# A change to a kernel

A Trainium2 kernel in raw Bass. Each change is traced through the code before it is run; then its result is given, and at the end why.

## The inputs

From the reference program:

~~~python
D_MODEL = 1024
BATCH = 1
SEQ = 256
DEPTH = 2
ATT_HEADS = 8
ATT_HEAD_DIM = 64
ATT_W = ATT_HEADS * ATT_HEAD_DIM
Q_BLOCK = 128
SSM_GROUP = 16
SSM_GROUPS = 16
SSM_W = SSM_GROUP * SSM_GROUPS
SSM_STATE = 64
DT_MIN = 1e-3
DT_MAX = 1e-1
CONV_W = 256
CONV_K = 31
N_BRANCH = 3
D_FF = 2816
N_EXPERTS = 8
TOP_K = 2
D_FF_EXPERT = 3584
N_DENSE = (DEPTH + 1) // 2
N_MOE = DEPTH // 2
EPS = 1e-6
Q_END = ATT_W
K_END = 2 * ATT_W
V_END = 3 * ATT_W
F_END = V_END + ATT_HEADS
U_END = F_END + SSM_W
C_END = U_END + 2 * CONV_W
N_IN = C_END + N_BRANCH * D_MODEL
SPLITS = [Q_END, K_END, V_END, F_END, U_END, C_END]
kernel_name = "gated_parallel_fox_s5_conformer_moe_trunk"
~~~

The reference program's inputs, by name, type and shape:

~~~text
x: float32 [1, 256, 1024]
g_mix: float32 [2, 1024]
w_in: float32 [2, 1024, 5384]
b_in: float32 [2, 5384]
ssm_a_re: float32 [2, 16, 64]
ssm_a_im: float32 [2, 16, 64]
ssm_log_dt: float32 [2, 16]
ssm_b_re: float32 [2, 16, 64, 16]
ssm_b_im: float32 [2, 16, 64, 16]
ssm_c_re: float32 [2, 16, 16, 64]
ssm_c_im: float32 [2, 16, 16, 64]
ssm_d: float32 [2, 16, 16]
ssm_w_glu: float32 [2, 256, 512]
conv_w: float32 [2, 31, 256]
conv_b: float32 [2, 256]
conv_ln_g: float32 [2, 256]
conv_ln_b: float32 [2, 256]
w_att_out: float32 [2, 512, 1024]
w_ssm_out: float32 [2, 256, 1024]
w_conv_out: float32 [2, 256, 1024]
w_o: float32 [2, 1024, 1024]
g_ffn: float32 [2, 1024]
ffn_w_gate: float32 [1, 1024, 2816]
ffn_w_up: float32 [1, 1024, 2816]
ffn_w_down: float32 [1, 2816, 1024]
moe_w_router: float32 [1, 1024, 8]
moe_b_router: float32 [1, 8]
moe_w_gate: float32 [1, 8, 1024, 3584]
moe_w_up: float32 [1, 8, 1024, 3584]
moe_w_down: float32 [1, 8, 3584, 1024]
g_final: float32 [1024]
~~~

## The kernel

This version passes the check below. Parts that the changes do not touch are left out, as marked.

~~~python
from contextlib import ExitStack
import concourse.bass as bass
from concourse import mybir
P = 128
F32 = mybir.dt.float32
U32 = mybir.dt.uint32
ALU = mybir.AluOpType
ACT = mybir.ActivationFunctionType
AX_X = mybir.AxisListType.X
EPS = 1e-6
MASKED = -1e30
TWO_PI = 6.283185307179586
# ... lines 13 to 16 left out
RING = 4
EXPERT_RING = 7
SLOT = 4096
MIX_LOADS = 16
def hybrid_trunk(nc, t, out):
    DEPTH, D, N_IN = t["w_in"].shape
    T = t["x"].shape[1]
    KT, TT = D // P, T // P
    G, S, GH = t["ssm_b_re"].shape[1:]
    H = (N_IN - 3 * D - G * GH - 2 * t["conv_w"].shape[2]) // (3 * 64 + 1)
    DH = 64
    AW = H * DH
# ... lines 29 to 33 left out
    DFF = t["ffn_w_gate"].shape[2]
    NE, _, DFE = t["moe_w_gate"].shape[1:]
    NJ = G * S // P
    HJ = NJ // 2
    PAD = CK - 1
    assert (D, T, AW, G * GH, CW, NJ) == (1024, 256, 512, 256, 256, 8) and DEPTH == 2
    ctx = ExitStack()
    with ctx:
        def sb(name, shape, dt=F32):
            return ctx.enter_context(nc.sbuf_tensor(name, shape, dt))
# ... lines 44 to 47 left out
        phase = arena[:, at:at + 2 * HJ * T].rearrange("p (c j t) -> p c j t", c=2, t=T)
        at += 2 * HJ * T
        state = arena[:, at:at + 2 * HJ * T].rearrange("p (c j t) -> p c j t", c=2, t=T)
        at += 2 * HJ * T
        rot_tmp = arena[:, at:at + 1024].rearrange("p (c j t) -> p c j t", c=2, t=T)
        at += 1024
        back_flat = arena[:, at:at + 1024]
        back_tmp = back_flat.rearrange("p (c j t) -> p c j t", c=2, t=T)
        at += 1024
        assert at <= EXPERT_RING * SLOT
        def slot(s, k, n, first=0):
            return arena[:, s * SLOT + first:s * SLOT + first + k * n].rearrange("p (k n) -> p k n", n=n)
        x_sb = sb("x_sb", [P, TT, D])
        hn = sb("hn", [P, TT, D])
        merged = hn[:].rearrange("p a (b t) -> p (a b) t", t=T)
        mat_src = hn[:].rearrange("p a (b n) -> p (a b) n", n=512)
        hT = sb("hT", [P, KT, T])
        qT = sb("qT", [P, AW // P, T])
        k_pad = sb("k_pad", [P, H, T])
        v_sb = sb("v_sb", [P, TT, AW])
        f_left = sb("f_left", [P, T])
        f_right = sb("f_right", [P, 4, T])
        f_sum = sb("f_sum", [64, T])
        probs = sb("probs", [P, 4, 384])
        probsT = sb("probsT", [P, 4, 384])
        attT = sb("attT", [P, AW // P, T])
        uT = sb("uT", [P, 2, T])
        conv_in = sb("conv_in", [P, 2, PAD + T])
        conv_acc = sb("conv_acc", [P, 2, T])
        conv_sig = sb("conv_sig", [P, 2, T])
        ssm_z = uT
        ssm_g = sb("ssm_g", [P, 2, T])
        ssm_sig = ssm_g
        b_mat = sb("b_mat", [P, 2, HJ, P])
# ... lines 82 to 87 stand in the diff
        ones_row = sb("ones_row", [1, P])
        b_mask = sb("b_mask", [P, HJ * 8])
        c_mask = sb("c_mask", [P, 2, 8])
        f_scale = sb("f_scale", [64, H + 1])
        f_shift = sb("f_shift", [64, H + 1])
        NROW = 30 + 12 + 8 + 8 + 8 + CK * CW // P
        rows = back_flat[:, 512:512 + DEPTH * P].rearrange("p (l n) -> p l n", l=DEPTH)
        cols = sb("cols", [P, DEPTH, NROW])
# ... lines 96 to 100 left out
        b_raw = sb("b_raw", [P, 2, DEPTH, NJ, GH])
        b_bar = sb("b_bar", [P, 2, NJ, GH])
        b_tmp = back_flat[:, 0:2 * NJ * GH].rearrange("p (c j h) -> p c j h", c=2, j=NJ)
        c_raw = sb("c_raw", [P, 2, DEPTH, 2, S])
        wf = sb("wf", [P, KT, 64])
        bf = sb("bf", [64, DEPTH])
        w_router = sb("w_router", [P, KT, NE])
        b_router = sb("b_router", [1, NE])
        g_final = qT[:].rearrange("p a t -> p (a t)")
        fz = rot_tmp[0:64, 0]
        SC = DEPTH * NJ
        sm = sb("sm", [P, 14, SC])
        rot_pow = sb("rot_pow", [P, 2, 8, SC])
        st = sb("st", [P, 5, 3, TT])
        att_max = sb("att_max", [P, 2, 4])
        att_sum = sb("att_sum", [P, 2, 4])
        att_rs = sb("att_rs", [P, 2, 4])
        ln_r = rot_tmp[:, 0, 0]
        logits = sb("logits", [P, TT, NE])
        top = sb("top", [P, TT, 8])
        top_at = sb("top_at", [P, TT, 8], U32)
# ... lines 122 to 128 stand in the diff
            return bank[b][:, :].rearrange("p (a t) -> p a t", a=2)
        BI = 0
        QK = 30
        GM, GF = 42, 50
        SD, CB, LG, LB = 58, 60, 62, 64
        CWC = 66
        def sems(names):
            return {n: ctx.enter_context(nc.semaphore(n)) for n in names.split()}
        slot_full = [ctx.enter_context(nc.semaphore(f"slot_full{i}")) for i in range(RING)]
        expert_full = [ctx.enter_context(nc.semaphore(f"expert_full{i}")) for i in range(EXPERT_RING)]
        g = sems("x_in rows_in states_in mats_in side_in gain_in final_in out_done "
# ... lines 140 to 146 stand in the diff
                   pe_s=8, dve_max=2, act_exp=16, dve_p=4, pe_pt=8, act_pt=8, pe_att=4, dve_att=8,
                   dve_conv=2, pe_ln=2, dve_ln=4, act_ln=1, act_conv=2, pe_out=12, dve_merge=4, pe_wo=2, dve_wo=4,
                   act_ss=2, dve_rv=1, act_sd=1, dve_hn=1, act_hn=1, pe_tr=4, dve_ht=4, act_ht=4)
        S_ = sems(" ".join(PER))
        loads, used_at = [], []
        def k_tiles(w):
            return w.rearrange("(k p) n -> p k n", p=P)
        def load(used, *parts):
            s = len(loads) % RING
            loads.append([(slot(s, src.shape[1], src.shape[2], first), src) for src, first in parts])
            used_at.append(used)
        FF_CH = [(c, min(512, DFF - c)) for c in range(0, DFF, 512)]
        mix_at, ffn_at = [], None
        for l in range(DEPTH):
# ... lines 161 to 164 left out
            for n, (a, b) in enumerate(((0, AW), (AW, V_AT), (V_AT, F_AT), (U_AT, C_AT), (C_AT, G_AT))):
                load(used("pe_proj", (2, 4, 6, 8, 10)[n]), (k_tiles(w[:, a:b]), 0))
            for n, c in enumerate(range(G_AT, N_IN, 512)):
# ... lines 168 to 170 left out
            load(used("pe_out", 12), (k_tiles(t["w_ssm_out"][l]), 0), (k_tiles(t["w_conv_out"][l]), 2 * D))
            load(used("pe_wo", 1), (k_tiles(t["w_o"][l, 0:512]), 0))
            load(used("pe_wo", 2), (k_tiles(t["w_o"][l, 512:D]), 0))
            assert len(loads) == mix_at[l] + MIX_LOADS
            if l == 0:
                ffn_at = len(loads)
                for n, (c, w_) in enumerate(FF_CH):
                    tiles = (c + w_) // P
                    load((g["gate_used"], n + 1), (k_tiles(t["ffn_w_gate"][0][:, c:c + w_]), 0))
                    load((g["ffn_up_done"], tiles), (k_tiles(t["ffn_w_up"][0][:, c:c + w_]), 0))
                    load((g["ffn_down_done"], tiles), (k_tiles(t["ffn_w_down"][0][c:c + w_, :]), 0))
        N_LOADS = len(loads)
        full_at, count = [], [0] * RING
        for n, parts in enumerate(loads):
            count[n % RING] += 16 * len(parts)
            full_at.append(count[n % RING])
        last_in_slot = [max(n for n in range(N_LOADS) if n % RING == s) for s in range(RING)]
        E_CH = DFE // 512
        E_LOADS = 3 * E_CH
# ... lines 190 to 196 stand in the diff
            sp.dma_start(x_sb[:], t["x"][0].rearrange("(a p) d -> p a d", p=P)).then_inc(g["x_in"], 16)
            for n, parts in enumerate(loads):
                if n >= RING:
# ... lines 200 to 227 stand in the diff
        @block.gpsimd
        def _(pool):
            done = [0]
            def link(ins):
                done[0] += 1
                ins.then_inc(g["pool_order"], 1)
                pool.wait_ge(g["pool_order"], done[0])
            def const(ins):
                ins.then_inc(g["pool_const"], 1)
            link(pool.memset(ident[:], 0.0))
            const(pool.affine_select(out=ident[:], in_=ident[:], compare_op=ALU.not_equal, fill=1.0, base=0,
                                     pattern=[[-1, P]], channel_multiplier=1))
            link(pool.memset(causal[:], 0.0))
            const(pool.affine_select(out=causal[:], in_=causal[:], compare_op=ALU.is_ge, fill=MASKED, base=0,
                                     pattern=[[-1, P]], channel_multiplier=1))
            link(pool.memset(c_mask[:, 0, :], 1.0))
            link(pool.affine_select(out=c_mask[:, 0, :], in_=c_mask[:, 0, :], compare_op=ALU.is_ge, fill=0.0, base=0,
                                    pattern=[[-GH, 8]], channel_multiplier=1))
            link(pool.affine_select(out=c_mask[:, 0, :], in_=c_mask[:, 0, :], compare_op=ALU.is_ge, fill=0.0,
                                    base=GH - 1, pattern=[[GH, 8]], channel_multiplier=-1))
            link(pool.tensor_scalar(c_mask[:, 1, :], c_mask[:, 0, :], -1.0, None, ALU.mult))
            link(pool.memset(b_mask[:], 0.0))
            link(pool.memset(b_mask[0:64, 0:3 * 10 + 1:10], 1.0))
            link(pool.memset(b_mask[64:P, 1:3 * 10 + 2:10], 1.0))
            link(pool.memset(f_scale[:], 0.0))
            link(pool.memset(f_shift[:], 0.0))
            link(pool.memset(f_scale[0:H, H:H + 1], 8.0))
            link(pool.memset(f_shift[32:32 + H, H:H + 1], 1.0))
            link(pool.affine_select(out=f_scale[:, 0:H], in_=f_scale[:, 0:H], compare_op=ALU.not_equal, fill=-8.0,
                                    base=-32, pattern=[[-1, H]], channel_multiplier=1))
            const(pool.affine_select(out=f_shift[:, 0:H], in_=f_shift[:, 0:H], compare_op=ALU.not_equal, fill=1.0,
                                     base=0, pattern=[[-1, H]], channel_multiplier=1))
            link(pool.memset(k_pad[:], 0.0))
            link(pool.memset(conv_in[:], 0.0))
            const(pool.iota(e_iota[:], [[1, NE]], base=0, channel_multiplier=0,
                            allow_small_or_imprecise_dtypes=True))
            pool.wait_ge(g["dve_const"], 2)
            def forget_weights(l):
                for at_ in (0, 32):
                    pool.dma_start(wf[:, :, at_:at_ + H], k_tiles(t["w_in"][l][:, F_AT:U_AT])).then_inc(g["side_in"], 16)
# ... lines 268 to 272 left out
            for l in range(DEPTH):
# ... lines 274 to 288 left out
                for half in range(2):
# ... lines 290 to 310 left out
                    link(pool.memset(cs[:, :, 0:1], 1.0))
                    link(pool.memset(sn[:, :, 0:1], 0.0))
                    w, n = 1, 0
                    while w < T:
                        zj = j0 + half * HJ
                        z_re, z_im = (rot_pow[:, c, n, zj:zj + HJ].rearrange("p (j o) -> p j o", o=1)
                                      .to_broadcast([P, HJ, w]) for c in range(2))
                        tmp = [back_tmp.rearrange("p c j t -> p (c j t)")[:, a * HJ * w:(a + 1) * HJ * w]
                               .rearrange("p (j t) -> p j t", t=w) for a in range(2)]
                        link(pool.tensor_tensor(tmp[0], cs[:, :, 0:w], z_re, ALU.mult))
                        link(pool.tensor_tensor(tmp[1], sn[:, :, 0:w], z_im, ALU.mult))
                        link(pool.tensor_tensor(cs[:, :, w:2 * w], tmp[0], tmp[1], ALU.subtract))
                        link(pool.tensor_tensor(tmp[0], cs[:, :, 0:w], z_im, ALU.mult))
                        link(pool.tensor_tensor(tmp[1], sn[:, :, 0:w], z_re, ALU.mult))
                        last = pool.tensor_tensor(sn[:, :, w:2 * w], tmp[0], tmp[1], ALU.add)
                        w, n = 2 * w, n + 1
                        if w < T:
                            link(last)
                        else:
                            last.then_inc(S_["pool_phase"], 1)
                            pool.wait_ge(S_["pool_phase"], l * PER["pool_phase"] + half + 1)
                    for q in range(2):
# ... lines 333 to 335 left out
                        c_, s_ = (phase[:, c, 2 * q:2 * q + 2] for c in range(2))
                        ta, tb = back_tmp[:, 0], back_tmp[:, 1]
                        link(pool.tensor_tensor(ta, y_im, s_, ALU.mult))
                        link(pool.tensor_tensor(tb, y_re, s_, ALU.mult))
                        link(pool.tensor_tensor(y_re, y_re, c_, ALU.mult))
                        link(pool.tensor_tensor(y_im, y_im, c_, ALU.mult))
                        link(pool.tensor_tensor(y_re, y_re, ta, ALU.subtract))
# ... lines 343 to 348 stand in the diff
            for l in range(DEPTH):
                def row_load(at, src):
                    act.dma_start(rows[at:at + src.shape[0], l, :], src).then_inc(g["rows_in"], 16)
                row_load(BI, t["b_in"][l, U_AT:N_IN].rearrange("(r n) -> r n", n=P))
                row_load(QK, t["b_in"][l, 0:F_AT].rearrange("(r n) -> r n", n=P))
                row_load(GM, t["g_mix"][l].rearrange("(r n) -> r n", n=P))
                row_load(GF, t["g_ffn"][l].rearrange("(r n) -> r n", n=P))
# ... lines 356 to 363 left out
            for l in range(DEPTH):
                for c, (b, cc) in enumerate((("ssm_b_re", "ssm_c_re"), ("ssm_b_im", "ssm_c_im"))):
                    act.dma_start(b_raw[:, c, l], t[b][l].rearrange("(j a) s h -> (a s) j h", a=2)).then_inc(g["mats_in"], 16)
                    act.dma_start(c_raw[:, c, l], t[cc][l].rearrange("(i a) h s -> (a h) i s", i=2)).then_inc(g["mats_in"], 16)
            for l in range(DEPTH):
                act.wait_ge(g["pe_params"], l + 1)
                act.activation(cols[:, l], bank[7 - l][:, 0:NROW], ACT.Copy).then_inc(g["act_params"], 1)
# ... lines 371 to 376 left out
            def norm(m, gain):
                if m == 0:
                    act.wait_ge(g["x_in"], 16)
                else:
                    act.wait_ge(g["acc_read"] if m % 2 == 0 else S_["dve_wo"], {1: 4, 2: 4, 3: 8, 4: 4 + 4 * NE}[m])
                for a in range(TT):
                    act.activation(hn[:, a], x_sb[:, a], ACT.Square, accum_out=st[:, m, 0, a:a + 1]).then_inc(S_["act_ss"], 1)
# ... lines 384 to 386 left out
                act.activation(hn[:, 1], x_sb[:, 1], ACT.Copy, scale=st[:, m, 2, 1:2]).then_inc(S_["act_hn"], 1)
# ... lines 388 to 390 left out
                for b in (2, 3):
                    act.wait_ge(S_["pe_tr"], m * PER["pe_tr"] + b + 1)
                    for a in range(2):
                        k = 2 * b + a
                        act.activation(hT[:, k], halves(b)[:, a], ACT.Copy,
                                       scale=cols[:, m // 2, gain + k:gain + k + 1]).then_inc(S_["act_ht"], 1)
            def gate_sigmoids(l, first, last):
                for n in range(first, last):
                    act.wait_ge(S_["pe_gate"], l * PER["pe_gate"] + n + 1)
                    for a in range(2):
                        i = 2 * n + a
                        act.activation(gates[:, i], halves(6 + n % 2)[:, a], ACT.Sigmoid,
                                       bias=cols[:, l, BI + 6 + i:BI + 7 + i]).then_inc(S_["act_gate"], 1)
            def mats(l, half):
                for n in range(4):
# ... lines 406 to 411 left out
                    act.activation(dst, bank[n][:, :], ACT.Copy).then_inc(S_["act_mats"], 1)
# ... lines 413 to 422 left out
            def probs_out(l, grp):
                for h in range(4):
# ... lines 425 to 427 left out
                    act.activation(probsT[:, h], bank[h][:, 0:384], ACT.Copy).then_inc(S_["act_pt"], 1)
            for l in range(DEPTH):
                norm(2 * l, GM)
                for b in range(4):
                    act.wait_ge(S_["pe_proj"], l * PER["pe_proj"] + b + 1)
                    for a in range(2):
                        j = 2 * (b % 2) + a
                        src = halves(4 + b)[:, a]
                        if b < 2:
                            act.activation(qT[:, j], src, ACT.Identity,
                                           bias=cols[:, l, QK + j:QK + j + 1]).then_inc(S_["act_qk"], 1)
                        else:
                            if b == 2 and a == 0:
                                act.wait_ge(g["pool_const"], 4)
                            for o in range(2):
                                r = slice(64 * o, 64 * o + 64)
                                act.activation(k_pad[r, 2 * j + o], src[r], ACT.Identity,
                                               bias=cols[r, l, QK + 4 + j:QK + 5 + j]).then_inc(S_["act_qk"], 1)
# ... lines 446 to 450 left out
                for a in range(2):
                    act.activation(conv_sig[:, a], halves(5)[:, a], ACT.Sigmoid,
                                   bias=cols[:, l, BI + 4 + a:BI + 5 + a]).then_inc(S_["act_cg"], 1)
# ... lines 454 to 466 left out
                for a in range(2):
                    act.activation(conv_sig[:, a], conv_acc[:, a], ACT.Silu, scale=cols[:, l, LG + a:LG + a + 1],
                                   bias=cols[:, l, LB + a:LB + a + 1]).then_inc(S_["act_conv"], 1)
# ... lines 470 to 472 left out
                act.activation(ssm_sig[:], halves(5)[:, :], ACT.Sigmoid).then_inc(S_["act_glu"], 1)
                norm(2 * l + 1, GF)
                if l == 0:
                    for f in range(N_FF):
                        act.wait_ge(g["ffn_up_done"], f + 1)
                        if f >= 2:
                            act.wait_ge(g["ffn_hidden"], f - 1)
                        act.activation(silu_g[:, f % 2], halves(4 + f % 4)[:, 0], ACT.Silu).then_inc(g["ffn_act_silu"], 1)
# ... lines 481 to 492 stand in the diff
            counts = {}
            def step(ins, sem=g["dve_order"]):
                counts[id(sem)] = counts.get(id(sem), 0) + 1
                ins.then_inc(sem, 1)
                dve.wait_ge(sem, counts[id(sem)])
            step(dve.memset(wf[:], 0.0), g["dve_const"])
            step(dve.memset(bf[:], 0.0), g["dve_const"])
# ... lines 500 to 505 left out
            step(dve.tensor_copy(ldt_row[:].rearrange("r (a s) -> r a s", a=2),
                                 ldt[:].rearrange("r (a o) -> r a o", o=1).to_broadcast([16, 2, S])), g["dve_const"])
            dve.wait_ge(g["pe_params"], 3)
            step(dve.tensor_copy(scol[:], bank[5][:, 0:48]))
# ... lines 510 to 514 left out
            step(dve.tensor_scalar(sm[:, 2], sm[:, 1], 1.0 / TWO_PI, ROUND_MAGIC, ALU.mult, ALU.add))
            step(dve.tensor_scalar(sm[:, 2], sm[:, 2], ROUND_MAGIC, None, ALU.subtract))
            for part in (TWO_PI_A, TWO_PI_B, TWO_PI_C):
                step(dve.scalar_tensor_tensor(sm[:, 1], sm[:, 2], -part, sm[:, 1], ALU.mult, ALU.add))
            step(dve.tensor_scalar(sm[:, 4], sm[:, 1], 3.1415925, -3.1415925, ALU.min, ALU.max))
            step(dve.scalar_tensor_tensor(sm[:, 5], sm[:, 4], -1.0, sm[:, 4], ALU.mult, ALU.max))
            step(dve.tensor_scalar(sm[:, 5], sm[:, 5], -1.0, TWO_PI / 4, ALU.mult, ALU.add), g["dve_theta"])
# ... lines 522 to 622 left out
            for l in range(DEPTH):
# ... lines 624 to 672 left out
                for a in range(2):
                    last = dve.tensor_tensor(conv_acc[:, a], conv_acc[:, a], ln_r[:], ALU.mult)
# ... lines 675 to 678 left out
                for i in range(4):
# ... lines 680 to 684 left out
                    step(dve.tensor_tensor(m_, halves(b0)[:, :], gt[0], ALU.mult))
                    dve.wait_ge(S_["pe_out"], l * PER["pe_out"] + 3 * i + 2)
                    step(dve.tensor_tensor(rot_tmp[:, 0], halves(b0 + 1)[:, :], gt[1], ALU.mult))
                    dve.wait_ge(S_["pe_out"], l * PER["pe_out"] + 3 * i + 3)
                    step(dve.tensor_tensor(rot_tmp[:, 1], halves(b0 + 2)[:, :], gt[2], ALU.mult))
                    step(dve.tensor_tensor(m_, m_, rot_tmp[:, 0], ALU.add))
                    step(dve.tensor_tensor(m_, m_, rot_tmp[:, 1], ALU.add), S_["dve_merge"])
                dve.wait_ge(S_["pe_wo"], l * PER["pe_wo"] + 2)
                for n, b in enumerate((6, 7, 0, 1)):
                    xs = x_sb[:, n // 2, (n % 2) * 512:(n % 2 + 1) * 512]
                    step(dve.tensor_tensor(xs, xs, bank[b][:, :], ALU.add), S_["dve_wo"])
                norm(2 * l + 1, GF)
                if l == 0:
                    for f in range(N_FF):
                        dve.wait_ge(g["ffn_act_silu"], f + 1)
                        if f >= 4:
                            dve.wait_ge(g["ffn_down_done"], f - 3)
                        dve.tensor_tensor(hidden[:, f % 4], silu_g[:, f % 2], halves(4 + f % 4)[:, 1],
                                          ALU.mult).then_inc(g["ffn_hidden"], 1)
                    dve.wait_ge(g["ffn_down_done"], N_FF)
                    for n in range(4):
                        xs = x_sb[:, n // 2, (n % 2) * 512:(n % 2 + 1) * 512]
                        step(dve.tensor_tensor(xs, xs, bank[n][:, :], ALU.add), g["acc_read"])
                else:
                    dve.wait_ge(g["pe_router"], 2)
                    for a in range(TT):
                        step(dve.tensor_copy(logits[:, a], bank[4 + a][:, 0:NE]), g["router_read"])
                        step(dve.max(top[:, a], logits[:, a]))
                        step(dve.max_index(top_at[:, a], top[:, a], logits[:, a]))
                    step(dve.tensor_copy(top_f[:], top_at[:]))
                    r_ = [rt[:, :, k:k + 1] for k in range(4)]
                    step(dve.tensor_tensor(r_[0], top[:, :, 1:2], top[:, :, 0:1], ALU.subtract), g["router_read"])
                    dve.wait_ge(g["act_top"], 1)
# ... lines 718 to 742 stand in the diff
            dve.wait_ge(g["gain_in"], 16)
            for a in range(TT):
                step(dve.tensor_tensor(hn[:, a], hn[:, a], g_final, ALU.mult), g["final_in"] if a else g["dve_order"])
        @block.tensor
        def _(pe):
            pe.wait_ge(g["pool_const"], 1)
            pe.wait_ge(g["rows_in"], 9 * 16 * DEPTH)
            for l in range(DEPTH):
                pe.transpose(bank[7 - l][:, 0:NROW], rows[0:NROW, l], ident[0:NROW, 0:NROW]).then_inc(g["pe_params"], 1)
            pe.wait_ge(g["states_in"], 48)
            pe.transpose(bank[5][:, 0:32], srow[:], ident[0:32, 0:32])
            pe.wait_ge(g["dve_const"], 5)
            pe.transpose(bank[5][:, 32:48], ldt_row[:], ident[0:16, 0:16]).then_inc(g["pe_params"], 1)
            def arrived(n):
                pe.wait_ge(slot_full[n % RING], full_at[n])
            def weights(n, k, w, first=0):
                return slot(n % RING, k, w, first)
            def product(o, lhs, rhs, n, first=True, last=True):
                for k in range(n):
                    ins = pe.matmul(o, lhs(k), rhs(k), start=(first and k == 0), stop=(last and k == n - 1))
                return ins
            def feature_tile(o, w, c):
                return product(o, lambda k: w[:, k, c:c + P], lambda k: hT[:, k], KT)
            def norm(m):
                pe.wait_ge(S_["dve_hn"], m * PER["dve_hn"] + 1)
                pe.wait_ge(S_["act_hn"], m * PER["act_hn"] + 1)
                for b in range(4):
                    for a in range(2):
                        for tt in range(TT):
                            k = 2 * b + a
                            ins = pe.transpose(halves(b)[:, a, tt * P:(tt + 1) * P], hn[:, tt, k * P:(k + 1) * P], ident[:])
# ... lines 774 to 851 left out
            for l in range(DEPTH):
# ... lines 853 to 869 left out
                product(bank[2][0:64, 0:T], lambda k: wf[:, k], lambda k: hT[:, k], KT).then_inc(S_["pe_proj"], 1)
# ... lines 871 to 903 left out
                product(halves(6)[:, 0], lambda k: mean_mat[:], lambda k: conv_acc[:, k], 2).then_inc(S_["pe_ln"], 1)
                states_out(l, 1)
                pe.wait_ge(S_["dve_ln"], l * PER["dve_ln"] + 1)
                product(halves(7)[:, 0], lambda k: mean_mat[:], lambda k: conv_sig[:, k], 2).then_inc(S_["pe_ln"], 1)
# ... lines 908 to 921 left out
                for i in range(4):
                    b0 = 3 * (i % 2)
                    if i >= 2:
                        pe.wait_ge(S_["dve_merge"], l * PER["dve_merge"] + i - 1)
# ... lines 926 to 936 left out
                pe.wait_ge(S_["dve_merge"], l * PER["dve_merge"] + 4)
# ... lines 938 to 946 left out
                def down(f, wd, kk, first, last):
                    for n in range(4):
                        a, h = n // 2, n % 2
                        ins = pe.matmul(bank[n][:, :], hidden[:, f % 4, a * P:(a + 1) * P],
                                        wd[:, kk, h * 512:(h + 1) * 512], start=first, stop=last)
                    ins.then_inc(g["ffn_down_done"], 1)
                    return ins
                if l == 0:
                    for f in range(N_FF + 1):
                        if f < N_FF:
                            c, kk = f // 4, f % 4
                            n0 = ffn_at + 3 * c
                            wid = FF_CH[c][1]
                            if kk == 0:
                                arrived(n0)
                                arrived(n0 + 1)
                            if f >= 4:
                                pe.wait_ge(g["ffn_hidden"], f - 3)
                            b = halves(4 + f % 4)
                            ig = feature_tile(b[:, 0], weights(n0, KT, wid), kk * P)
                            iu = feature_tile(b[:, 1], weights(n0 + 1, KT, wid), kk * P)
                            iu.then_inc(g["ffn_up_done"], 1)
                            if kk == wid // P - 1:
                                ig.then_inc(g["gate_used"], 1)
                        if f > 0:
                            p_ = f - 1
                            c, kk = p_ // 4, p_ % 4
                            if kk == 0:
                                arrived(ffn_at + 3 * c + 2)
                            pe.wait_ge(g["ffn_hidden"], p_ + 1)
                            wid = FF_CH[c][1]
                            ins = down(p_, weights(ffn_at + 3 * c + 2, wid // P, D), kk, p_ == 0, p_ == N_FF - 1)
                else:
                    pe.wait_ge(g["side_in"], 16 * 6)
                    for a in range(TT):
                        o = bank[4 + a][:, 0:NE]
                        pe.matmul(o, ones_row[:], b_router[:], start=True, stop=False)
# ... lines 984 to 1014 stand in the diff
        "moe_w_gate", "moe_w_up", "moe_w_down", "g_final"]
def kernel(**inputs):
    import numpy as np
    import concourse.bacc as bacc
    from concourse.bass_utils import run_bass_kernel_spmd
    nc = bacc.Bacc("TRN2", target_bir_lowering=False, num_devices=1)
    arrays, t = {}, {}
# ... lines 1022 to 1029 left out
~~~

## The check

Each version is built for the chip and then run in the instruction-level simulator with its race detector on. The run must end, and the outputs must be finite and agree with the reference within bounds. A version can fail by a data race, a semaphore race, a deadlock, NaN or inf, wrong values, a read of memory that it has not written, or a refusal by the build. The simulator fills memory that was never written with NaN and refuses most reads of bytes that still belong to an earlier tile.

## Change 1, to the kernel above

~~~diff
--- before.py
+++ after.py
@@ -82,6 +82,17 @@
         c_mat = sb("c_mat", [P, 2, HJ, P])
         silu_g = probs[:].rearrange("p a b -> p (a b)")[:, 0:2 * T].rearrange("p (r t) -> p r t", t=T)
         hidden = probsT[:].rearrange("p a b -> p (a b)")[:, 0:4 * T].rearrange("p (r t) -> p r t", t=T)
+        probs_f, probsT_f = (b[:].rearrange("p a b -> p (a b)") for b in (probs, probsT))
+        e_silu = probs_f[:, 0:1024].rearrange("p (r n) -> p r n", n=512)
+        spreadT = probs_f[:, 1024:1024 + T]
+        e_hidden = probsT_f[:, 0:1024].rearrange("p (r n) -> p r n", n=512)
+        pick = conv_in[:, :, 0:P]
+        spread = probsT_f[:, 1024:1024 + TT * P].rearrange("p (a n) -> p a n", a=TT)
+        e_hiddenT = v_sb[:].rearrange("p a (b n) -> p a b n", n=P)
+        picked = k_pad[:, 0:4].rearrange("p a (b n) -> p (a b) n", n=P)
+        e_out = k_pad[:, 4:8].rearrange("p a t -> p (a t)")
+        acc_f = conv_acc[:].rearrange("p a t -> p (a t)")
+        before, ones_mat, slot_iota = acc_f[:, 0:P], acc_f[:, P:2 * P], acc_f[:, 2 * P:3 * P]
         ident = sb("ident", [P, P])
         causal = sb("causal", [P, P])
         mean_mat = sb("mean_mat", [P, P])
@@ -122,7 +133,11 @@
         top_f = sb("top_f", [P, TT, 8])
         rt = sb("rt", [P, TT, 4])
         e_iota = sb("e_iota", [P, NE])
-        w_exp = sb("w_exp", [P, TT, NE])
+        w_exp = sb("w_exp", [P, TT, NE + 1])
+        chosen = sb("chosen", [P, TT, NE])
+        place = sb("place", [P, TT, NE + 1])
+        most = sb("most", [P, 1])
+        crowded = sb("crowded", [P, 1], mybir.dt.int32)
         w_tmp = sb("w_tmp", [P, TT, NE])
         bank = [ctx.enter_context(nc.psum_tensor(f"bank{i}", [P, 512], F32)) for i in range(8)]
         def halves(b):
@@ -140,7 +155,9 @@
                  "gate_used pe_params act_params "
                  "pool_const pool_order dve_const dve_order act_order dve_theta act_trig dve_states "
                  "ffn_up_done ffn_act_silu ffn_hidden ffn_down_done acc_read "
-                 "pe_router router_read act_top")
+                 "pe_router router_read act_top "
+                 "dve_second pool_route dve_route pe_route dve_pick pe_picked dve_picked pe_spread dve_spread "
+                 "pe_e_turned act_e_turned act_e_out pe_combined")
         PER = dict(pe_proj=10, act_qk=12, dve_v=2, dve_fz=2, act_f=2, dve_f=9, dve_u=2, act_cg=2, dve_cv=2,
                    pool_mats=8, pe_mats=8, act_mats=8, pool_phase=2, pe_bu=4, dve_bu=4, dve_scan=4, pool_back=4,
                    pe_y=2, dve_z=2, act_gelu=1, pe_glu=2, act_glu=1, dve_glu=1, pe_gate=12, act_gate=24,
@@ -190,7 +207,6 @@
         assert E_LOADS % EXPERT_RING == 0 and DFE % 512 == 0
         E_TURNS = E_LOADS // EXPERT_RING
         N_FF = DFF // P
-        N_FE = DFE // P
         block = ctx.enter_context(nc.Block())
         @block.sync
         def _(sp):
@@ -200,28 +216,30 @@
                     sp.wait_ge(*used_at[n - RING])
                 for dst, src in parts:
                     sp.dma_start(dst, src).then_inc(slot_full[n % RING], 16)
-            with sp.Fori(0, NE) as e:
+            def expert_loads(e, v):
                 for j in range(E_LOADS):
                     s, c = j % EXPERT_RING, j // 3
-                    if j < RING:
-                        sp.wait_ge(*used_at[last_in_slot[s]])
-                    elif j < EXPERT_RING:
-                        sp.wait_ge(S_["dve_merge"], DEPTH * PER["dve_merge"])
-                    e_, j_ = (e, j - EXPERT_RING) if j >= EXPERT_RING else (e - 1, j - EXPERT_RING + E_LOADS)
-                    if j_ % 3 == 0:
-                        sp.wait_ge(g["gate_used"], e_ * E_CH + (len(FF_CH) + j_ // 3 + 1))
-                    else:
-                        sp.wait_ge(g["ffn_up_done" if j_ % 3 == 1 else "ffn_down_done"],
-                                   e_ * N_FE + (N_FF + 4 * (j_ // 3) + 4))
-                    name = ("moe_w_gate", "moe_w_up", "moe_w_down")[j % 3]
-                    w = t[name][0, bass.ds(e, 1)]
+                    v_, j_ = (v, j - EXPERT_RING) if j >= EXPERT_RING else (v - 1, j - EXPERT_RING + E_LOADS)
+                    name, base = (("gate_used", len(FF_CH)), ("ffn_up_done", N_FF), ("ffn_down_done", N_FF))[j_ % 3]
+                    sp.wait_ge(g[name], v_ * E_CH + (base + j_ // 3 + 1))
+                    w = t[("moe_w_gate", "moe_w_up", "moe_w_down")[j % 3]][0, bass.ds(e, 1)]
                     if j % 3 < 2:
                         src = w[:, :, c * 512:(c + 1) * 512].rearrange("o (k p) n -> p (o k) n", p=P)
                         dst = slot(s, KT, 512)
                     else:
                         src = w[:, c * 512:(c + 1) * 512, :].rearrange("o (k p) n -> p (o k) n", p=P)
                         dst = slot(s, 4, D)
+                    if j < RING:
+                        sp.wait_ge(*used_at[last_in_slot[s]])
+                    elif j < EXPERT_RING:
+                        sp.wait_ge(S_["dve_merge"], DEPTH * PER["dve_merge"])
                     sp.dma_start(dst, src).then_inc(expert_full[s], 16)
+            with sp.Fori(0, NE) as e:
+                expert_loads(e, e)
+            sp.wait_ge(g["dve_route"], 2)
+            with sp.If(sp.value_load(crowded[0:1, 0:1], min_val=0, max_val=1) > 0):
+                with sp.Fori(0, NE) as e:
+                    expert_loads(e, e + NE)
             sp.wait_ge(g["final_in"], 1)
             sp.dma_start(out[0].rearrange("(a p) d -> p a d", p=P), hn[:]).then_inc(g["out_done"], 16)
             sp.wait_ge(g["out_done"], 16)
@@ -343,6 +361,11 @@
                         pool.tensor_tensor(y_im, y_im, tb, ALU.add).then_inc(S_["pool_back"], 1)
                         pool.wait_ge(S_["pool_back"], l * PER["pool_back"] + pair + 1)
             pool.wait_ge(S_["dve_merge"], DEPTH * 4)
+            link(pool.memset(acc_f[:, 0:2 * P], 1.0))
+            pool.affine_select(out=before, in_=before, compare_op=ALU.is_ge, fill=0.0, base=-1,
+                               pattern=[[1, P]], channel_multiplier=-1).then_inc(g["pool_route"], 1)
+            pool.iota(slot_iota, [[1, P]], base=0, channel_multiplier=0,
+                      allow_small_or_imprecise_dtypes=True).then_inc(g["pool_route"], 1)
             pool.dma_start(g_final, t["g_final"].rearrange("(o d) -> o d", o=1).to_broadcast([P, D])).then_inc(g["gain_in"], 16)
         @block.scalar
         def _(act):
@@ -481,12 +504,29 @@
                 else:
                     act.wait_ge(g["router_read"], 3)
                     act.activation(rt[:, :, 1:2], rt[:, :, 0:1], ACT.Exp).then_inc(g["act_top"], 1)
+                    def expert(v):
+                        def turn_back(c):
+                            act.wait_ge(g["pe_e_turned"], v * E_CH + (c + 1))
+                            act.wait_ge(g["ffn_down_done"], v * E_CH + (N_FF + max(c - 1, 0)))
+                            act.activation(e_hiddenT[:, c % 2], bank[4][:, :].rearrange("p (b n) -> p b n", n=P),
+                                           ACT.Copy).then_inc(g["act_e_turned"], 1)
+                        for c in range(E_CH):
+                            act.wait_ge(g["gate_used"], v * E_CH + (len(FF_CH) + c + 1))
+                            act.wait_ge(g["ffn_hidden"], v * E_CH + (N_FF + max(c - 1, 0)))
+                            act.activation(e_silu[:, c % 2], bank[c % 2][:, :], ACT.Silu).then_inc(g["ffn_act_silu"], 1)
+                            if c:
+                                turn_back(c - 1)
+                        turn_back(E_CH - 1)
+                        act.wait_ge(g["ffn_down_done"], v * E_CH + (N_FF + E_CH))
+                        for h in range(2):
+                            act.activation(e_out[:, h * 512:(h + 1) * 512], bank[5 + h][:, :],
+                                           ACT.Copy).then_inc(g["act_e_out"], 1)
                     with act.Fori(0, NE) as e:
-                        for f in range(N_FE):
-                            act.wait_ge(g["ffn_up_done"], e * N_FE + (N_FF + f + 1))
-                            act.wait_ge(g["ffn_hidden"], e * N_FE + (N_FF + f - 1))
-                            act.activation(silu_g[:, f % 2], halves(4 + f % 4)[:, 0],
-                                           ACT.Silu).then_inc(g["ffn_act_silu"], 1)
+                        expert(e)
+                    with act.If(act.value_load(crowded[0:1, 0:1], min_val=0, max_val=1) > 0):
+                        with act.Fori(0, NE) as e:
+                            expert(e + NE)
+                        act.wait_ge(g["acc_read"], 4 + 8 * NE)
             norm(4, None)
         @block.vector
         def _(dve):
@@ -718,25 +758,69 @@
                     step(dve.tensor_scalar(r_[2], r_[1], 1.0, None, ALU.add))
                     step(dve.reciprocal(r_[2], r_[2]))
                     step(dve.tensor_tensor(r_[3], r_[1], r_[2], ALU.mult))
+                    step(dve.memset(w_exp[:], 0.0))
+                    step(dve.memset(place[:], -1.0))
                     for a in range(TT):
-                        step(dve.tensor_scalar(w_exp[:, a], e_iota[:], top_f[:, a, 0:1], rt[:, a, 2:3],
+                        step(dve.tensor_scalar(w_exp[:, a, 0:NE], e_iota[:], top_f[:, a, 0:1], rt[:, a, 2:3],
                                                ALU.is_equal, ALU.mult))
                         step(dve.tensor_scalar(w_tmp[:, a], e_iota[:], top_f[:, a, 1:2], rt[:, a, 3:4],
                                                ALU.is_equal, ALU.mult))
-                    step(dve.tensor_tensor(w_exp[:], w_exp[:], w_tmp[:], ALU.add))
+                    step(dve.tensor_tensor(w_exp[:, :, 0:NE], w_exp[:, :, 0:NE], w_tmp[:], ALU.add))
+                    for a in range(TT):
+                        step(dve.tensor_scalar(chosen[:, a], e_iota[:], top_f[:, a, 0:1], None, ALU.is_equal))
+                        step(dve.scalar_tensor_tensor(chosen[:, a], e_iota[:], top_f[:, a, 1:2], chosen[:, a],
+                                                      ALU.is_equal, ALU.add),
+                             g["dve_route"] if a else g["dve_order"])
+                    dve.wait_ge(g["pe_route"], 3)
+                    for a in range(TT):
+                        step(dve.scalar_tensor_tensor(place[:, a, 0:NE], bank[6 + a][:, 0:NE], 1.0, chosen[:, a],
+                                                      ALU.add, ALU.mult))
+                    step(dve.tensor_scalar(place[:, :, 0:NE], place[:, :, 0:NE], 1.0, None, ALU.subtract))
+                    step(dve.reduce_max(most[:], bank[5][:, 0:NE], AX_X))
+                    step(dve.tensor_scalar(crowded[:], most[:], P + 0.5, None, ALU.is_gt), g["dve_route"])
+                    dve.wait_ge(g["pool_route"], 2)
+                    def build_pick(e):
+                        for a in range(TT):
+                            at_ = place[:, a, e:e + 1] if isinstance(e, int) else place[:, a, bass.ds(e, 1)]
+                            wt = w_exp[:, a, e:e + 1] if isinstance(e, int) else w_exp[:, a, bass.ds(e, 1)]
+                            dve.tensor_scalar(pick[:, a], slot_iota, at_, None, ALU.is_equal)
+                            last = dve.tensor_scalar(spread[:, a], slot_iota, at_, wt, ALU.is_equal, ALU.mult)
+                        last.then_inc(g["dve_pick"], 1)
+                    def read_picked(v):
+                        for n, b in enumerate((7, 4)):
+                            dve.wait_ge(g["pe_picked"], v * 2 + (n + 1))
+                            gain = cols[:, 1, GF + 4 * n:GF + 4 * n + 4].rearrange("p (k o) -> p k o", o=1)
+                            dve.tensor_tensor(picked[:, 4 * n:4 * n + 4],
+                                              bank[b][:, :].rearrange("p (k n) -> p k n", n=P),
+                                              gain.to_broadcast([P, 4, P]), ALU.mult).then_inc(g["dve_picked"], 1)
+                    def expert(e, v, p_):
+                        for c in range(E_CH):
+                            dve.wait_ge(g["ffn_act_silu"], v * E_CH + (N_FF + c + 1))
+                            dve.wait_ge(g["ffn_up_done"], v * E_CH + (N_FF + c + 1))
+                            dve.tensor_tensor(e_hidden[:, c % 2], e_silu[:, c % 2], bank[2 + c % 2][:, :],
+                                              ALU.mult).then_inc(g["ffn_hidden"], 1)
+                            if c == 3:
+                                dve.wait_ge(g["pe_spread"], v + 1)
+                                dve.tensor_copy(spreadT, bank[7][:, 0:T]).then_inc(g["dve_spread"], 1)
+                                build_pick(e + 1)
+                        read_picked(v + (1 + p_))
+                        dve.wait_ge(g["acc_read"], v * 4 + 4)
+                        for n in range(4):
+                            dve.wait_ge(g["pe_combined"], v * 4 + (n + 1))
+                            xs = x_sb[:, n // 2, (n % 2) * 512:(n % 2 + 1) * 512]
+                            dve.tensor_tensor(xs, xs, bank[n][:, :], ALU.add).then_inc(g["acc_read"], 1)
+                    build_pick(0)
+                    read_picked(0)
                     with dve.Fori(0, NE) as e:
-                        for f in range(N_FE):
-                            dve.wait_ge(g["ffn_act_silu"], e * N_FE + (N_FF + f + 1))
-                            dve.wait_ge(g["ffn_down_done"], e * N_FE + (N_FF + f - 3))
-                            dve.tensor_tensor(hidden[:, f % 4], silu_g[:, f % 2], halves(4 + f % 4)[:, 1],
-                                              ALU.mult).then_inc(g["ffn_hidden"], 1)
-                        dve.wait_ge(g["ffn_down_done"], e * N_FE + (N_FF + N_FE))
-                        dve.wait_ge(g["acc_read"], e * 4 + 4)
-                        for n in range(4):
-                            a = n // 2
-                            xs = x_sb[:, a, (n % 2) * 512:(n % 2 + 1) * 512]
-                            dve.scalar_tensor_tensor(xs, bank[n][:, :], w_exp[:, a, bass.ds(e, 1)], xs,
-                                                     ALU.mult, ALU.add).then_inc(g["acc_read"], 1)
+                        expert(e, e, 0)
+                    with dve.If(dve.value_load(crowded[0:1, 0:1], min_val=0, max_val=1) > 0):
+                        dve.tensor_scalar(place[:], place[:], float(P), None, ALU.subtract).then_inc(g["dve_second"], 1)
+                        dve.wait_ge(g["dve_second"], 1)
+                        build_pick(0)
+                        read_picked(NE + 1)
+                        with dve.Fori(0, NE) as e:
+                            expert(e, e + NE, 1)
+                        dve.wait_ge(g["acc_read"], 4 + 8 * NE)
             dve.wait_ge(g["acc_read"], 4 + 4 * NE)
             norm(4, None)
             dve.wait_ge(S_["act_hn"], 5)
@@ -984,31 +1068,84 @@
                         product(o, lambda k: hT[:, k, a * P:(a + 1) * P], lambda k: w_router[:, k], KT,
                                 first=False).then_inc(g["pe_router"], 1)
                     pe.wait_ge(g["router_read"], 2)
+                    pe.wait_ge(g["dve_route"], 1)
+                    pe.wait_ge(g["pool_route"], 2)
+                    pe.matmul(bank[6][:, 0:NE], before, chosen[:, 0], start=True, stop=True).then_inc(g["pe_route"], 1)
+                    pe.matmul(bank[7][:, 0:NE], ones_mat, chosen[:, 0], start=True, stop=False)
+                    pe.matmul(bank[7][:, 0:NE], before, chosen[:, 1], start=False, stop=True).then_inc(g["pe_route"], 1)
+                    product(bank[5][:, 0:NE], lambda k: ones_mat, lambda k: chosen[:, k], 2).then_inc(g["pe_route"], 1)
+                    def gather(v):
+                        pe.wait_ge(g["dve_pick"], v + 1)
+                        for n, b in enumerate((7, 4)):
+                            for k in range(4):
+                                f0 = (4 * n + k) * P
+                                ins = product(bank[b][:, k * P:(k + 1) * P], lambda a: hn[:, a, f0:f0 + P],
+                                              lambda a: pick[:, a], TT)
+                            ins.then_inc(g["pe_picked"], 1)
+                    def expert(e, v, p_):
+                        def e_arrived(j):
+                            pe.wait_ge(expert_full[j % EXPERT_RING], v * (16 * E_TURNS) + 16 * (j // EXPERT_RING + 1))
+                        def turn(c):
+                            pe.wait_ge(g["ffn_hidden"], v * E_CH + (N_FF + c + 1))
+                            if c:
+                                pe.wait_ge(g["act_e_turned"], v * E_CH + c)
+                            for k in range(4):
+                                ins = pe.transpose(bank[4][:, k * P:(k + 1) * P],
+                                                   e_hidden[:, c % 2, k * P:(k + 1) * P], ident[:])
+                            ins.then_inc(g["pe_e_turned"], 1)
+                        def e_down(c):
+                            e_arrived(3 * c + 2)
+                            pe.wait_ge(g["act_e_turned"], v * E_CH + (c + 1))
+                            wd = slot((3 * c + 2) % EXPERT_RING, 4, D)
+                            for k in range(4):
+                                for h in range(2):
+                                    ins = pe.matmul(bank[5 + h][:, :], e_hiddenT[:, c % 2, k],
+                                                    wd[:, k, h * 512:(h + 1) * 512],
+                                                    start=(c + k == 0), stop=(c == E_CH - 1 and k == 3))
+                            ins.then_inc(g["ffn_down_done"], 1)
+                        pe.wait_ge(g["dve_picked"], v * 2 + (2 + 2 * p_))
+                        for c in range(E_CH):
+                            e_arrived(3 * c)
+                            if c < 2:
+                                pe.wait_ge(g["acc_read"], v * 4 + (c + 1))
+                            else:
+                                pe.wait_ge(g["ffn_act_silu"], v * E_CH + (N_FF + c - 1))
+                            w = slot(3 * c % EXPERT_RING, KT, 512)
+                            product(bank[c % 2][:, :], lambda k: picked[:, k], lambda k: w[:, k],
+                                    KT).then_inc(g["gate_used"], 1)
+                            if c:
+                                turn(c - 1)
+                            e_arrived(3 * c + 1)
+                            if c < 2:
+                                pe.wait_ge(g["acc_read"], v * 4 + (c + 3))
+                            else:
+                                pe.wait_ge(g["ffn_hidden"], v * E_CH + (N_FF + c - 1))
+                            w = slot((3 * c + 1) % EXPERT_RING, KT, 512)
+                            product(bank[2 + c % 2][:, :], lambda k: picked[:, k], lambda k: w[:, k],
+                                    KT).then_inc(g["ffn_up_done"], 1)
+                            if c:
+                                e_down(c - 1)
+                            if c == 3:
+                                for a in range(TT):
+                                    ins = pe.transpose(bank[7][:, a * P:(a + 1) * P], spread[:, a], ident[:])
+                                ins.then_inc(g["pe_spread"], 1)
+                        turn(E_CH - 1)
+                        e_down(E_CH - 1)
+                        pe.wait_ge(g["dve_spread"], v + 1)
+                        gather(v + (1 + p_))
+                        pe.wait_ge(g["act_e_out"], v * 2 + 2)
+                        for n in range(4):
+                            a, h = n // 2, n % 2
+                            pe.matmul(bank[n][:, :], spreadT[:, a * P:(a + 1) * P], e_out[:, h * 512:(h + 1) * 512],
+                                      start=True, stop=True).then_inc(g["pe_combined"], 1)
+                    gather(0)
                     with pe.Fori(0, NE) as e:
-                        def e_arrived(j):
-                            pe.wait_ge(expert_full[j % EXPERT_RING], e * (16 * E_TURNS) + 16 * (j // EXPERT_RING + 1))
-                        for f in range(N_FE + 1):
-                            if f < N_FE:
-                                c, kk = f // 4, f % 4
-                                if kk == 0:
-                                    e_arrived(3 * c)
-                                    e_arrived(3 * c + 1)
-                                pe.wait_ge(g["ffn_hidden"], e * N_FE + (N_FF + f - 3))
-                                b = halves(4 + f % 4)
-                                ig = feature_tile(b[:, 0], slot(3 * c % EXPERT_RING, KT, 512), kk * P)
-                                iu = feature_tile(b[:, 1], slot((3 * c + 1) % EXPERT_RING, KT, 512), kk * P)
-                                iu.then_inc(g["ffn_up_done"], 1)
-                                if kk == 3:
-                                    ig.then_inc(g["gate_used"], 1)
-                            if f > 0:
-                                p_ = f - 1
-                                c, kk = p_ // 4, p_ % 4
-                                if kk == 0:
-                                    e_arrived(3 * c + 2)
-                                if p_ == 0:
-                                    pe.wait_ge(g["acc_read"], e * 4 + 4)
-                                pe.wait_ge(g["ffn_hidden"], e * N_FE + (N_FF + f))
-                                down(p_, slot((3 * c + 2) % EXPERT_RING, 4, D), kk, p_ == 0, p_ == N_FE - 1)
+                        expert(e, e, 0)
+                    with pe.If(pe.value_load(crowded[0:1, 0:1], min_val=0, max_val=1) > 0):
+                        gather(NE + 1)
+                        with pe.Fori(0, NE) as e:
+                            expert(e, e + NE, 1)
+                        pe.wait_ge(g["acc_read"], 4 + 8 * NE)
 _INS = ["x", "g_mix", "w_in", "b_in", "ssm_a_re", "ssm_a_im", "ssm_log_dt", "ssm_b_re", "ssm_b_im", "ssm_c_re",
         "ssm_c_im", "ssm_d", "ssm_w_glu", "conv_w", "conv_b", "conv_ln_g", "conv_ln_b", "w_att_out", "w_ssm_out",
         "w_conv_out", "w_o", "g_ffn", "ffn_w_gate", "ffn_w_up", "ffn_w_down", "moe_w_router", "moe_b_router",
~~~

### Trace

1. Hunks in order.
- Views: `e_silu`, `spreadT` on probs; `e_hidden`, `spread` on probsT; `pick` on conv_in; `e_hiddenT` on v_sb; `picked`, `e_out` on k_pad; `before`, `ones_mat`, `slot_iota` on conv_acc.
- Tensors: `w_exp` grows to NE+1 columns; `chosen`, `place`, `most`, `crowded` are new.
- Thirteen semaphores are added; `N_FE` goes.
- sync: `expert_loads`, waits by chunk, then a conditional second pass.
- gpsimd: memset, affine_select and iota on conv_acc.
- scalar: silu, turn-back and e_out over banks 0, 1, 4, 5, 6.
- vector: places, pick, spread, hidden, accumulation.
- tensor: route matmuls (5, 6, 7), gather (7, 4), gate (0, 1), up (2, 3), turn (4), down (5, 6), spread transpose (7), combine (0 to 3).

2. Shapes. probs has 4*384 = 1536 columns. `e_silu` takes 0:1024 and `spreadT` 1024:1280; probsT is split alike. k_pad[:, 0:4] gives 8 tiles of 128, and `e_out` has 1024 columns. v_sb becomes [P,2,4,128]. The three conv_acc views end at 384 of 512. SBUF growth is about 220 bytes per partition. Left-out allocations prevent a total, so that sum stays open but small.

3. Are the old owners finished? The pool memset follows `pool.wait_ge(S_["dve_merge"], DEPTH * 4)`, that is 8. The last merge needs pe_out, which needs the convolution's Silu read of conv_acc. Attention's readers of probs, probsT, k_pad and v_sb also lie before the layer-1 merge, and everything new follows the router. The conv_in padding is overwritten only after layer 1, its last user.

4. Route arithmetic. The affine condition is -1 - p + i >= 0, so `before`[p,i] is 1 for p < i. As stationary operand it yields, for token i, the number of earlier chosen tokens. Bank 7 adds all of tile 0 to the prefix of tile 1, with start then no start, which accumulates. `place` is (count+1)*chosen - 1: -1 if unchosen, else the rank. Column 8 stays -1 from the memset, and w_exp column 8 stays 0. `pool_route` 2 covers both pool instructions, and the memset was linked.

5. Route banks. Bank 5 held logits; PE waits `router_read` 2, after both copies. `dve_route` 1 is the increment of `chosen[:,1]`, and 2 is `crowded`. Vector waits `pe_route` 3. Gather(0) overwrites banks 7 and 4 only after `dve_pick` 1, behind the step that read bank 7. Operands are legal: the one PSUM input per vector instruction is kept, and the int32 output lies in SBUF.

6. Weight ring: E_CH=7, 21 loads, 7 slots. At e=0, j=0: j_=14, a down: -7+22+4+1 = 20, already met by 22. j=1: gate, -7+6+5+1 = 5, met by 6. j=6: j_=20, down 22, met. Middle trip, j=9: j_=2, v=e: down_done 7e+23, e_down(0). PE needs load 9 for gate 3, and e_down(0) was issued at c=1. In general load 3c needs e_down(c-3), while PE has issued e_down(c-2) before gate c. Next expert, j=0 needs e_down(4). No cycle. Slots 4 to 6 keep the merge wait, before the DMA.

7. Gate and up banks. Could PE overwrite an accumulating bank? Combine n of expert v-1 is read at acc_read 4v+n+1. Gate c<2 waits 4v+c+1, up c<2 waits 4v+c+3: exact. For c=2 gate waits silu 22+7v+1, the read of chunk 0; c=6 waits +5, chunk 4. Up waits ffn_hidden by the same count. Combine writes banks 0 to 3 after turn(6), which waited ffn_hidden for chunk 6, itself behind the last silu.

8. Scalar buffers. silu c waits ffn_hidden +max(c-1,0): for c=2 it is 1, so slot 0 is free. c=0 and c=1 wait for the whole previous expert. turn_back(c) waits down_done +max(c-1,0): c=2 needs e_down(0), the last reader of that half. PE turn(c) waits act_e_turned 7v+c, the read of bank 4 by turn_back(c-1). `e_hidden[c%2]` is rewritten after up_done c, issued behind turn(c-1), hence behind turn(c-2).

9. Is there a cycle at c=3? Vector, having written hidden 3, waits pe_spread. PE must pass e_down(2), needing turn_back(2), which needs silu 3 and turn(2). silu 3 needs gate 3 and hidden count 2; turn(2) needs hidden 3 in count. All are earlier. The transpose into bank 7 follows dve_picked, so the gathered data was read.

10. Pick and spread. build_pick(e+1) rewrites `pick` after read_picked(v) saw gather(v) complete, and `spread` after pe_spread v+1. Gather(v+1) waits dve_pick v+2: counts are 1 before the loop and v+2 after expert v's build. At v=7 it needs 9 and gets it; index 8 lies inside the nine columns. Gather writes bank 7 after dve_spread v+1, and bank 4 after e_down(6) waited for turn_back(6). turn(0) of the next expert follows dve_picked 2v+4, both reads.

11. e_out and banks 5, 6. Scalar writes e_out after down_done 22+7v+7, issued behind the previous combine; the Trainium skill's TensorE page says matmuls complete in program order. PE waits act_e_out 2v+2 before combining, so e_down(0) of the next expert is safe too. `spreadT` is rewritten after vector waited all four pe_combined.

12. Values. hn holds x scaled by the norm without gain; read_picked multiplies by cols[:,1,GF+...], the same gain as hT. Gather gives [feature, slot], gate [slot, 512], turn [ff, slot], down [slot, 512], combine [token, 512], with the weight inside spread. Empty slots are zeros: silu(0)*0 = 0. x is added in place behind `acc_read` 4v+4.

13. Second pass. An expert has at most 256 tokens, so subtracting 128 covers the rest; column 8 becomes -129. build_pick makes dve_pick 10, and gather(9) waits 10. Expert v=8 waits dve_picked 16+4 = 20; ten reads give 20. Its gather(10) waits 11, met. acc_read starts at 36 and ends at 68. sync, scalar, vector and PE all test the same `crowded`. sync waits dve_route 2; scalar and PE are behind vector's later increments. Without crowding, norm(4) needs 36 and gets it.

14. hn at the end. Scalar's Square overwrites hn in norm(4). The last gather precedes the last combine on PE, so acc_read 36 (or 68) orders it.

15. Whether If and value_load build on each engine the Trainium skill does not say. The riskiest new access is vector rewriting `spread` and `pick` for the next expert during the current one; `dve.wait_ge(g["pe_spread"], v + 1)` and the earlier read_picked close it. No fault was found, so the forecast is a pass, with residual risk in the conditional blocks and the unseen space total.

Verdict before the run: it passes the check (chance of passing: 82 in 100).

### Result

The version passed the check.

## Why change 1 passed

A near version deadlocked:

~~~text
DeadlockException: Deadlock detected!
simulate(): machine quiescent with 8 timeline(s) still parked — deadlock:
  Core 0: DVE waits for an instruction of its own.
  The program has branches, so an instruction said to be still to come may never run.
  Core 0: DVE is stuck at I-3128 (Reciprocal, kernel.py:590): dve_order (Sem125) is 346 and must be >= 347. DVE I-3135 (TensorTensor, kernel.py:828) would add 1, but comes 4 instructions after this wait, on the same engine.
  Core 0: SP is stuck at I-456 (DMACopy, kernel.py:244): final_in (Sem117) is 0 and must be >= 1. DVE I-3137 (TensorTensor, kernel.py:828) would add 1, but comes 5 instructions after I-3128, where DVE is stuck.
[cut]
~~~

From that version to this one:

~~~diff
--- before.py
+++ after.py
@@ -157,5 +157,5 @@
                  "ffn_up_done ffn_act_silu ffn_hidden ffn_down_done acc_read "
                  "pe_router router_read act_top "
-                 "pool_route dve_route pe_route dve_pick pe_picked dve_picked pe_spread dve_spread "
+                 "dve_second pool_route dve_route pe_route dve_pick pe_picked dve_picked pe_spread dve_spread "
                  "pe_e_turned act_e_turned act_e_out pe_combined")
         PER = dict(pe_proj=10, act_qk=12, dve_v=2, dve_fz=2, act_f=2, dve_f=9, dve_u=2, act_cg=2, dve_cv=2,
@@ -815,5 +815,6 @@
                         expert(e, e, 0)
                     with dve.If(dve.value_load(crowded[0:1, 0:1], min_val=0, max_val=1) > 0):
-                        step(dve.tensor_scalar(place[:], place[:], float(P), None, ALU.subtract))
+                        dve.tensor_scalar(place[:], place[:], float(P), None, ALU.subtract).then_inc(g["dve_second"], 1)
+                        dve.wait_ge(g["dve_second"], 1)
                         build_pick(0)
                         read_picked(NE + 1)
~~~

The easiest place to break was Vector's conditional block. `step` keeps its target in Python: `counts[id(sem)] = counts.get(id(sem), 0) + 1` runs once while the program is built, whether or not the branch is taken at run time. A skipped branch that holds a `step` on the default `dve_order` therefore leaves every later target one too high.

The near version held `step(dve.tensor_scalar(place[:], ...))` there. Its message fits: at a Reciprocal `dve_order` "is 346 and must be >= 347", and the only increment named is a later TensorTensor on the same engine. SP then starves on `final_in`. The message does not name the skipped instruction; the two-hunk difference pins it.

This version uses `.then_inc(g["dve_second"], 1)` and `dve.wait_ge(g["dve_second"], 1)`. The increment and its only wait share the branch, so `dve_order` does not depend on it. Other increments inside are raw, and the wait behind the block, `dve.wait_ge(g["acc_read"], 4 + 4 * NE)`, is 36, reached without it. The 68 waits stand inside the branches.

The rule comes from the code's `step`, confirmed by the message. The near run skipped the branch; with the same inputs this run likely did too, so the second pass is likely not run.

On a chip. No chip run of this version is shown, and a pass in the simulator leaves that open.

The trace in hindsight. The forecast was right, but no step closed the risk that broke the near version. Step 13 came nearest: it checked `acc_read` 36 without crowding, yet never asked whether `step` targets survive a skipped branch.

Step 2, "about 220 bytes": the printed declarations add 8 + 64 + 72 + 4 + 4 = 152 before any padding. Step 3, "everything new follows the router": Pool's memset of `acc_f` waits only for `dve_merge` 8, as the same step says.

The pass settles that If and value_load build (step 15) and that space suffices (step 2). Step 3 rested partly on left-out readers. Step 13's counts 10, 20 and 68 recount correctly, but likely not run.

To carry over. When instructions move into a runtime branch, check each helper that counts increments at build time: a semaphore counted inside the branch must not set wait targets behind it.
